# A change to a kernel

A Trainium2 kernel in raw Bass. Each change is traced through the code before it is run; then its result is given, and at the end why.

## The inputs

From the reference program:

~~~python
D_MODEL = 1024
BATCH = 1
SEQ = 1024
DEPTH = 1
CHUNK = 64
D_MLSTM = D_MODEL // 2
D_POOL = D_MODEL - D_MLSTM
N_HEADS = 4
HEAD_DIM = D_MLSTM // N_HEADS
CONV_WIDTH = 4
POOL_WINDOWS = (2, 4, 8, 16)
N_POOL_GROUPS = len(POOL_WINDOWS)
POOL_GROUP_DIM = D_POOL // N_POOL_GROUPS
N_EXPERT_GROUPS = 4
EXPERTS_PER_GROUP = 8
N_EXPERTS = N_EXPERT_GROUPS * EXPERTS_PER_GROUP
TOP_K = 2
D_EXPERT = D_MODEL // 2
MOE_BLOCK = 128
EPS = 1e-6
COL_U = 0
COL_V = COL_U + D_MLSTM
COL_O = COL_V + D_MLSTM
COL_I = COL_O + D_MLSTM
COL_F = COL_I + N_HEADS
COL_P = COL_F + N_HEADS
IN_COLS = COL_P + D_POOL
N_MIXERS = 3
N_HEADS_2 = 16
HEAD_DIM_2 = D_MODEL // N_HEADS_2
Q_BLOCK = 128
SG_CHUNK = 128
SG_WIDTH = D_MODEL
SG_GROUPS = 8
SG_GROUP_DIM = SG_WIDTH // SG_GROUPS
CONV_WIDTH_2 = 31
D_FF = 4 * D_MODEL
N_A = (DEPTH + 2) // N_MIXERS
N_B = (DEPTH + 1) // N_MIXERS
N_C = DEPTH // N_MIXERS
_drawn_inputs = setup_inputs
def setup_inputs(seed=0):
    out = dict(first_inputs(seed))
    for name, value in second_inputs(seed + 1).items():
        if name != "x":
            out[name + "_2"] = value
    return out
def setup_inputs(seed=0):
    import zlib
    import numpy as np
    out = dict(_drawn_inputs(seed))
    spreads = {}
    factors = {'b_igate': 200.0,
     'mlstm_norm_g': 3.845,
     'b_pool': 3.77,
     'b_router_group': 4.393,
     'b_router_expert': 4.141,
     'final_g': 2.733,
     'norm_mix_2': 7.982,
     'fox_q_norm_2': 8.0,
     'fox_k_norm_2': 8.0,
     'norm_mlp_2': 8.0}
    for name, (base, spread) in spreads.items():
        noise = np.random.default_rng([zlib.crc32(name.encode()), seed]).standard_normal(out[name].shape)
        drawn = base * np.exp(spread * noise) if base else spread * noise
        out[name] = jnp.asarray(drawn.astype(out[name].dtype))
    for name, factor in factors.items():
        out[name] = (out[name] * factor).astype(out[name].dtype)
    return out
~~~

## The kernel

This version passes the check below. Parts that the changes do not touch are left out, as marked.

~~~python
from contextlib import ExitStack
import concourse.bass as bass
from concourse import mybir
F32 = mybir.dt.float32
F32R = mybir.dt.float32r
I32 = mybir.dt.int32
U32 = mybir.dt.uint32
BF16 = mybir.dt.bfloat16
ALU = mybir.AluOpType
ACT = mybir.ActivationFunctionType
X = mybir.AxisListType.X
P = 128
S = 1024
# ... lines 14 to 16 left out
HALF = 512
EPS = 1e-6
SHIFT_A, SCALE_A, GATE_A, SHIFT_F, SCALE_F, GATE_F = range(6)
NEG = -3.0e38
# ... lines 21 to 24 left out
NE = 32
EG = 4
EPG = NE // EG
NG = EG + NE
# ... lines 29 to 32 left out
HF = 16
DH = 64
PAIRS = HF // 2
# ... lines 36 to 38 left out
def build(nc, a, out):
    top = ExitStack()
    with top:
# ... lines 42 to 45 left out
            def sem(name):
                sems.append(nc.alloc_semaphore(name))
                return sems[-1]
# ... lines 49 to 54 left out
        bank = [psum[:, i, :] for i in range(8)]
# ... lines 56 to 78 left out
        with ExitStack() as xs:
# ... lines 80 to 92 left out
            idb = sbuf(xs, "ident_bf16", [P, P], BF16)
            cm = sbuf(xs, "causal_bf16", [P, P], BF16)
            x_rest = nc.alloc_sbuf_tensor_at("first_residual_rows", [P, TT - 2, D], F32, offset=204288)
            phase(moe, x1_dram, normed_dram, moe_dram, late, rows_i, gate2, w_qkv, idb, cm, picks, chosen, first_raw, first_in, masks, x_rest)
            phase(attention, x1_dram, moe_dram, x2_dram, f_dram, heads_dram, late, rows_i, gate2, w_qkv, idb, cm, stored, gated, grow, o_ahead, w_ahead, picks, shift_parts, x_rest, free=False)
        phase(fox_out_mlp, place, x2_dram, heads_dram, x3_dram, parts, stored, gated, grow, o_ahead, w_ahead, out)
def mixer(nc, a, sbuf, sem, psum, bank, ident, ones, mhalf, mods, x1_dram, normed_dram, moe_dram, rows_dram, chosen, picks, first_raw, first_in, masks):
# ... lines 100 to 104 left out
    with ExitStack() as ctx:
# ... lines 106 to 132 left out
        wr = sbuf(ctx, "w_router", [P, KT, NG])
        br = sbuf(ctx, "b_router", [1, NG])
# ... lines 135 to 164 left out
        s_sq, s_e, s_rs, s_sc, s_tr, s_hh, s_hl = [sem("y_" + n) for n in
            ("square", "eps", "rstd", "scaled", "turned", "h_high", "h_low")]
# ... lines 167 to 179 left out
        qT, qs, uw, st, hn, bp = [half[:, n, :] for n in (0, 1, 2, 5, 6, 7)]
# ... lines 181 to 201 left out
        c_den, c_rc, c_sq, c_se, c_rs, c_cf, c_hn, c_h, c_t1, c_y, c_bp = [sem("r_" + n) for n in
            ("den", "recip", "square", "eps", "rstd", "factor", "hn", "turned", "gated", "y", "skip")]
        n_x1, n_sq, n_e, n_rs, n_sc, n_xn, n_tr, n_ht, n_lg, n_lc, n_gain, n_ch = [sem("norm_" + n) for n in
            ("x1", "square", "eps", "rstd", "scaled", "normed", "turned", "hT", "logits", "copied", "gain", "choice")]
# ... lines 206 to 222 left out
        def chunk(c):
            return slice(c * P, (c + 1) * P)
# ... lines 225 to 227 left out
        with nc.Block() as block:
            @block.sync
            def _(sp):
# ... lines 231 to 291 left out
                for n in range(NT):
                    if n + 2 < NT:
                        weights(n + 2)
                    if n == 0:
# ... lines 296 to 301 left out
                        sp.dma_start(wr[:, :, EG:NG], a["w_router_expert"][0].rearrange("(p k) n -> p k n", k=KT)).then_inc(d_router, 16)
                        sp.dma_start(br[:, 0:EG], a["b_router_group"]).then_inc(d_router, 16)
                        sp.dma_start(br[:, EG:NG], a["b_router_expert"]).then_inc(d_router, 16)
# ... lines 305 to 372 left out
            def _(pool):
# ... lines 374 to 379 left out
                pool.memset(gl8[:], NEG).then_inc(z, 1)
                pool.iota(io[:], [[1, NE]], base=0, channel_multiplier=0, allow_small_or_imprecise_dtypes=True).then_inc(z, 1)
                pool.iota(fix[:], [[0, HM], [1, 16]], base=1, channel_multiplier=0, allow_small_or_imprecise_dtypes=True).then_inc(z, 1)
# ... lines 383 to 387 left out
                pool.affine_select(out=ident[:], in_=ident[:], compare_op=ALU.not_equal, fill=1.0, base=0,
                                   pattern=[[-1, P]], channel_multiplier=1).then_inc(idm, 1)
# ... lines 390 to 398 left out
                def decay_log(c):
# ... lines 400 to 405 left out
                    pool.affine_select(out=d, in_=d, compare_op=ALU.is_ge, fill=NEG, base=0,
                                       pattern=[[0, HM], [1, P]], channel_multiplier=-1).then_inc(c_dl, 1)
# ... lines 408 to 456 left out
                pool.affine_select(out=masks[1][:], in_=masks[1][:], compare_op=ALU.is_gt, fill=0.0, base=0,
                                   pattern=[[1, P]], channel_multiplier=-1)
            @block.scalar
            def _(act):
# ... lines 461 to 481 left out
                def evac(n, hf):
# ... lines 483 to 489 left out
                    at = slice(hf * HALF, (hf + 1) * HALF)
# ... lines 491 to 493 left out
                    elif kind == "p":
                        ins = act.activation(pp[:, m, at], src, ACT.Copy)
                    elif kind == "o":
# ... lines 497 to 651 left out
            def _(dve):
# ... lines 653 to 822 left out
                for i in range(TT + 3):
# ... lines 824 to 843 left out
                    if 1 <= i < TT:
# ... lines 845 to 848 left out
                        dve.tensor_tensor(qs, qT, inter, ALU.mult).then_inc(c_qs, 1)
# ... lines 850 to 869 left out
                    if 0 <= lg < TT:
                        dve.wait_ge(n_lg, lg + 1)
                        dve.tensor_copy(gl8[:, lg, 0:EG], bank[7][:, 0:EG]).then_inc(n_lc, 1)
                        dve.tensor_copy(lg_row[:], bank[7][:, EG:NG]).then_inc(n_lc, 1)
# ... lines 874 to 918 left out
            def _(pe):
# ... lines 920 to 937 left out
                def product(n, hf, ks=range(KT)):
                    at = slice(hf * HALF, (hf + 1) * HALF)
# ... lines 940 to 1051 left out
                def out_product(ks, mark):
                    for k in ks:
                        pe.wait_ge(o_wl, wo_ks.index(k) + 1)
                        for hf in range(2):
                            at = slice(hf * HALF, (hf + 1) * HALF)
# ... lines 1057 to 1065 left out
                for i in range(TT + 3):
# ... lines 1067 to 1095 left out
                    if 0 <= lg < TT:
# ... lines 1097 to 1099 left out
                        for k in range(KT):
                            pe.matmul(bank[7][:, 0:NG], hTt[:, k, :], wr[:, k, :], start=(k == 0), stop=False)
                        pe.matmul(bank[7][:, 0:NG], ones[0:1, :], br[:], start=False, stop=True).then_inc(n_lg, 1)
# ... lines 1103 to 1106 left out
                    if i < TT:
# ... lines 1108 to 1116 left out
                        for h in range(HM):
                            at = num[:, h // 2, h % 2, :]
                            ins = pe.matmul(at, by_head(st)[:, h, :], vaug[:, i, h, :], start=True, stop=i == 0)
                            if i >= 1:
                                ins = pe.matmul(at, by_head(qs)[:, h, :], state[:, h, :], start=False, stop=True)
# ... lines 1122 to 1153 left out
def moe(nc, a, sbuf, sem, psum, bank, ident, ones, mhalf, mods, x1_dram, normed_dram, moe_dram, late, rows_i, gate2, w_qkv, idb, cm, picks, chosen, first_raw, first_in, masks, x_rest):
    gl8, gm8, em8, oh, mem, io = chosen
    with ExitStack() as ctx:
# ... lines 1157 to 1168 left out
        with ExitStack() as c2:
# ... lines 1170 to 1240 left out
            def split_high(act, kind, n, s, par, halves=(0, 1)):
                act.wait_ge(ld[kind], n * 16 + 16)
                for c in halves:
                    if not isinstance(s, int) or s >= 2:
                        act.wait_ge(s_us, s * 2 + (c - 3))
                    half = slice(c * HW_, (c + 1) * HW_)
                    act.activation(wh[:, par, half], raw[kind][:, half], ACT.Copy).then_inc(s_wh, 1)
            def split_low(dve, kind, s, par, halves=(0, 1)):
                for c in halves:
                    dve.wait_ge(s_wh, s * 2 + (c + 1))
                    half = slice(c * HW_, (c + 1) * HW_)
                    dve.tensor_tensor(wl[:, par, half], raw[kind][:, half], wh[:, par, half].bitcast(F32), ALU.subtract).then_inc(s_wl, 1)
            with nc.Block() as block:
# ... lines 1254 to 1306 left out
                def _(pool):
                    pool.memset(onerow[:], 1.0).then_inc(t_c, 1)
                    pool.iota(part[:], [[0, 1]], base=0, channel_multiplier=P, allow_small_or_imprecise_dtypes=True).then_inc(t_c, 1)
                    pool.iota(iblk[:], [[P, MAXB]], base=0, channel_multiplier=0, allow_small_or_imprecise_dtypes=True).then_inc(t_c, 1)
                    pool.iota(tok[:], [[P, TT]], base=0, channel_multiplier=1, allow_small_or_imprecise_dtypes=True).then_inc(t_c, 1)
                    pool.iota(ipos[:], [[1, P]], base=0, channel_multiplier=0, allow_small_or_imprecise_dtypes=True).then_inc(t_c, 1)
                    pool.iota(iop[:], [[2 * P, MAXB // 2]], base=0, channel_multiplier=0, allow_small_or_imprecise_dtypes=True).then_inc(t_c, 1)
# ... lines 1314 to 1350 left out
                    pool.tensor_copy(idb[:], ident[:]).then_inc(t_cz, 1)
                    pool.wait_ge(t_cz, 2)
                    pool.affine_select(out=cf, in_=cf, compare_op=ALU.is_ge, fill=-NEG, base=0,
                                       pattern=[[-1, P]], channel_multiplier=1).then_inc(t_cz, 1)
                    pool.wait_ge(t_cz, 3)
                    pool.tensor_copy(cm[:], cf).then_inc(t_cz, 1)
# ... lines 1357 to 1367 left out
                def _(pe):
# ... lines 1369 to 1417 left out
                    def products(n, u, left):
# ... lines 1419 to 1431 left out
                        for j in range(JT):
                            if j % 2 == 0:
                                pe.wait_ge(s_wl, down_at(n, left) * 2 + (j // 2 + 1))
                            for hf in range(2):
                                at = slice(hf * HALF, (hf + 1) * HALF)
# ... lines 1437 to 1585 left out
        ins = pe.matmul(out.rearrange("p (j t) -> p j t", t=P), ident[:], ident[:].unsqueeze(1).to_broadcast([P, HALF // P, P]), start=True, stop=True)
# ... lines 1587 to 1592 left out
def attention(nc, a, sbuf, sem, psum, bank, ident, ones, mhalf, mods, x1_dram, moe_dram, x2_dram, f_dram, o_dram, late, rows_i, gate2, w, idb, cm, s_st, s_wg, grow, o_ahead, w_ahead, picks, shift_parts, x_rest):
    w_pk = a["fox_w_in_2"][0].rearrange("(p k) n -> p k n", k=KT)
    w_out = a["fox_w_out_2"][0]
    with ExitStack() as outer:
        hTh = sbuf(outer, "fox_hT_high", [P, KT, S], F32R)
        hTl = sbuf(outer, "fox_hT_low", [P, KT, S], F32R)
        with ExitStack() as c2:
            W3 = 3 * P
            QUADS = TT // 2
            NG = PAIRS * 2 * QUADS
# ... lines 1603 to 1606 left out
            wf = sbuf(c2, "w_forget", [P, KT, HF])
            fb = sbuf(c2, "forget_bias", [HF, 1])
            lz = sbuf(c2, "forget_logits", [P, TT, HF])
            fr = sbuf(c2, "forget_rows", [HF, 2, HALF])
            stat = sbuf(c2, "join_stat", [P, TT, 4])
            last = sbuf(c2, "forget_last", [HF, 1])
            qs = [sbuf(c2, "q_stacked_even", [P, 2, S], F32R)]
            kh = [sbuf(c2, "k_high_twice_even", [P, 2, S], F32R)]
            kl = [sbuf(c2, "k_low_even", [P, 2, S], F32R)]
            va = sbuf(c2, "v_high_low", [P, 2, TT, 4 * DH], F32R)
            qk = sbuf(c2, "qk_rows", [P, 4, 2 * P])
            sq = sbuf(c2, "qk_square", [P, 2, 2 * P])
            ss = sbuf(c2, "qk_sums", [P, 2, 8])
            F = late[:, 0:2 * S].rearrange("p (h s) -> p h s", h=2)
            pe_ = late[:, 2 * S:2 * S + 11 * P]
            po_ = late[:, 2 * S + 11 * P:2 * S + 26 * P]
            o = late[:, 2 * S + 26 * P:3 * S + 26 * P]
            gq = sbuf(c2, "qk_gain", [P, 3])
            mn = sbuf(c2, "row_min", [P, 4])
            rs = sbuf(c2, "row_sum", [P, 4])
            results = [nc.alloc_sbuf_tensor_at(f"result{u}", [P, 2, D], F32, offset=at) for u, at in enumerate((196096, 181600, 157024))]
            z_first = nc.alloc_sbuf_tensor_at("final_rows", [P, 2, D], F32, offset=148832)
            junk = nc.alloc_sbuf_tensor_at("squares", [P, D], F32, offset=165216)
            qs.append(sbuf(c2, "q_stacked_odd", [P, 2, S], F32R))
            kh.append(sbuf(c2, "k_high_twice_odd", [P, 2, S], F32R))
            kl.append(sbuf(c2, "k_low_odd", [P, 2, S], F32R))
            pTh = sbuf(c2, "probsT_high", [P, 2, HALF], F32R)
            pTl = sbuf(c2, "probsT_low", [P, 2, HALF], F32R)
            rows = (slice(0, DH), slice(DH, P))
            final, fgain = [late[:, n * D:(n + 1) * D] for n in range(1, 3)]
            shift_cols = late[:, 6 * D:6 * D + 32 + KT]
            xr = [late[:, (4 + t) * D:(5 + t) * D] if t < 2 else x_rest[:, t - 2, :] for t in range(TT)]
            zr = [z_first[:, 0, :], z_first[:, 1, :], late[:, 0:D], *xr[0:TT - 3]]
            s_mg, s_x2, s_z, s_sq1, s_sq2, s_v1, s_v2, s_rt = [sem("j_" + n) for n in
                ("first_result", "second_residual", "final_scaled", "square", "squares", "eps", "second_eps", "rstd")]
            s_xn, s_tr, s_hh, s_hl, s_xo, s_kz = [sem("j_" + n) for n in ("normed", "turned", "high", "low", "out", "zeroed")]
            s_ct, s_ch, s_cl = sem("j_shift_turned"), sem("j_shift_high"), sem("j_shift_low")
            s_g = [[sem(f"j_gather{k}{u}") for u in range(3)] for k in range(2)]
            s_xs = [sem(f"j_store{t}") for t in range(TT)]
            s_wf, s_wfh, s_wfl, s_lz, s_ft, s_fx, s_fa, s_fe, s_fl, s_fm, s_fs, s_fst = [sem("v_" + n) for n in
                ("wforget", "high", "low", "logits", "turned", "rows", "abs", "exp", "ln", "log_forget", "sums", "stored")]
            s_la = sem("v_last")
            turned = [psum[:, b:b + 2, :].rearrange("p b (k t) -> p (b k) t", t=P) for b in (0, 2)]
            s_gain, s_gn, s_c = sem("a_gain"), sem("a_gain_scaled"), sem("a_consts")
            s_w, s_wh, s_wl = sem("a_w_loaded"), sem("a_w_high"), sem("a_w_low")
            s_pj, s_raw, s_vh, s_vl = sem("a_projected"), sem("a_qk_rows"), sem("a_v_high"), sem("a_v_low")
            s_sq, s_ss, s_e, s_rq, s_qn = sem("a_square"), sem("a_sums"), sem("a_eps"), sem("a_rstd"), sem("a_qk_normed")
            s_lg, s_add, s_ex, s_rc, s_p = sem("a_logits"), sem("a_forgotten"), sem("a_exp"), sem("a_recip"), sem("a_probs")
# ... lines 1655 to 1660 stand in the diff
                for b in range(blocks if 0 <= n < NG else 0):
                    y_block[n, b] = len(y_block)
                    z_block[n, b] = len(z_block) + len(z_batch)
            def number_batch(m):
                if 0 <= m < NB:
                    z_batch[m] = len(z_block) + len(z_batch)
            for m in range(3):
                number_batch(m)
            for n in heads:
                number(n - 1, 4)
                number(n, 1)
                number_batch(n // 2 + 3)
                number(n + 1, 2)
                number(n + 2, 3)
                number_batch(n // 2 + 4)
            def where(n):
                i, r = divmod(n, 2 * QUADS)
                return i, r // QUADS, r % QUADS
            def probs(n, u):
                g = n % QUADS
                buf = po_ if g % 2 else pe_
                width = (2 * g + 1 + u) * P
                start = 0 if u == 0 else (7 * P if g % 2 else 5 * P)
                return buf[:, start:start + width]
            with nc.Block() as block:
                @block.sync
                def _(sp):
                    def weights(m):
                        i, c = divmod(m, 2)
                        if m >= 1:
                            sp.wait_ge(s_wl, m)
                        for g in range(3):
                            sp.dma_start(w[:, :, g * P:(g + 1) * P], w_pk[:, 4 * c:4 * c + 4, g * D + i * P:g * D + (i + 1) * P]).then_inc(s_w, 16)
                    def forget(i, h):
                        if i >= 1:
                            sp.wait_ge(s_add, 16 * (i - 1) + 8 * h + 8)
                        sp.dma_start(F[:, h, :], f_dram[2 * i + h:2 * i + h + 1, :].to_broadcast([P, S])).then_inc(s_f[h], 16)
                    def forget_half(c):
                        at = slice(c * HALF, (c + 1) * HALF)
                        sp.wait_ge(s_fs, c + 1)
                        sp.dma_start(f_dram[:, at], fr[:, 1, :]).then_inc(s_fst, 16)
                        sp.wait_ge(s_fst, 16 * c + 16)
                        if c == 0:
                            sp.wait_ge(s_z, TT)
                            sp.wait_ge(s_xs[2], 16)
                        for h in range(2):
                            sp.dma_start(F[:, h, at], f_dram[h:h + 1, at].to_broadcast([P, HALF])).then_inc(s_f[h], 16)
                    def store(t):
# ... lines 1709 to 1713 left out
                    sp.dma_start(wf[:], w_pk[:, :, 3 * D:3 * D + HF]).then_inc(s_wf, 16)
# ... lines 1715 to 1725 left out
                    forget_half(1)
                    store(7)
                    weights(4)
                    for i in range(PAIRS):
                        if i + 1 < PAIRS:
                            forget(i + 1, 0)
                            forget(i + 1, 1)
                        for m in (2 * i + 5, 2 * i + 6):
                            if m < 2 * PAIRS:
                                weights(m)
                        if i == PAIRS - 1:
                            sp.wait_ge(s_pj, 2 * NT)
                            sp.dma_start(grow[:], mods[6 + GATE_A:7 + GATE_A, :].to_broadcast([P, D])).then_inc(s_wa, 16)
                            for k in range(6):
                                sp.dma_start(w_ahead[k][:], w_out[k * P:(k + 1) * P, :]).then_inc(s_wa, 16)
                            sp.wait_ge(s_st, 16 * (PAIRS - 1))
                            for k in range(7):
                                sp.dma_start(o_ahead[k][:], o_dram[k * P:(k + 1) * P, :]).then_inc(s_ah, 16)
                        sp.wait_ge(s_o, 8 * i + 8)
                        sp.dma_start(o_dram[i * P:(i + 1) * P, :], o[:]).then_inc(s_st, 16)
                    sp.wait_ge(s_ah, 112)
                @block.gpsimd
                def _(pool):
                    def gather(t):
                        if t >= 3:
                            pool.wait_ge(s_x2, t - 2)
                        for k in range(2):
                            pool.indirect_dma_start(results[t % 3][:, k, :], None, moe_dram,
                                                    bass.IndirectOffsetOnAxis(ap=rows_i[:, k, t:t + 1], axis=0)).then_inc(s_g[k][t % 3], 16)
                    def rstd(t):
                        pool.wait_ge(s_sq2, t + 1)
                        pool.tensor_scalar(stat[:, t, 2:3], stat[:, t, 0:1], EPS, EPS * EPS, ALU.mult, ALU.add).then_inc(s_v1, 1)
                        pool.tensor_scalar(stat[:, t, 0:1], stat[:, t, 0:1], 1.0, EPS, ALU.mult, ALU.add).then_inc(s_v1, 1)
                        pool.wait_ge(s_v1, 2 * t + 2)
                        pool.tensor_tensor(stat[:, t, 1:2], stat[:, t, 1:2], stat[:, t, 2:3], ALU.add).then_inc(s_v2, 1)
                        pool.wait_ge(s_v2, t + 1)
                        pool.tensor_tensor(stat[:, t, 2:4], stat[:, t, 0:2], mhalf[:].to_broadcast([P, 2]), ALU.pow).then_inc(s_rt, 1)
                    def root(m):
                        if not 0 <= m < NB:
                            return
                        pool.wait_ge(s_ss, m + 1)
                        pool.tensor_scalar(ss[:, m % 2, :], ss[:, m % 2, :], 1.0 / DH, EPS, ALU.mult, ALU.add).then_inc(s_e, 1)
                        pool.wait_ge(s_e, m + 1)
                        pool.tensor_tensor(ss[:, m % 2, :], ss[:, m % 2, :], mhalf[:].to_broadcast([P, 8]), ALU.pow).then_inc(s_rq, 1)
                    def clear_even():
                        pool.wait_ge(s_sq2, TT)
                        pool.memset(kl[0][:].bitcast(F32), 0.0).then_inc(s_c, 1)
                    def clear_odd():
                        for t in range(TT):
# ... lines 1775 to 1780 stand in the diff
                    gather(3)
                    rstd(0)
                    gather(4)
                    rstd(1)
                    gather(5)
                    rstd(2)
                    gather(6)
                    rstd(3)
                    gather(7)
                    rstd(4)
# ... lines 1791 to 1810 stand in the diff
                        if t == 0:
                            pe.wait_ge(s_cl, 1)
                        if t >= 2:
                            pe.wait_ge(s_hl, t - 1)
                        for hf in range(2):
                            pe.matmul(bank[2 * (t % 2) + hf], shift_parts[:], picks[:, hf * HALF:(hf + 1) * HALF], start=True, stop=False)
                        pe.wait_ge(s_xn, t + 1)
                        for k in range(KT):
                            ins = pe.matmul(turned[t % 2][:, k, :], xr[t][:, k:D:KT], ident[:], start=False, stop=k % 4 == 3, is_transpose=True)
                        ins.then_inc(s_tr, 1)
                    def turn_forget(c):
                        pe.wait_ge(s_lz, 4 * c + 4)
                        if c >= 1:
                            pe.wait_ge(s_fx, c)
                        for t in range(4):
                            ins = pe.transpose(bank[7][0:HF, t * P:(t + 1) * P], lz[:, 4 * c + t, :], ident[:])
                        ins.then_inc(s_ft, 1)
                    def project(q, ks):
                        if not 0 <= q < NT:
                            return
                        i, t = divmod(q, TT)
                        at = slice(t * P, (t + 1) * P)
                        cols = W3 + HF if i == 0 else W3
                        if i == 0:
                            pe.wait_ge(s_hl, t + 1)
                            pe.wait_ge(s_wfl, 1)
                        for k in ks:
                            if k == 0 and q >= 1:
                                pe.wait_ge(s_raw, q)
                                pe.wait_ge(s_vl, q)
                            if k % 4 == 0:
                                pe.wait_ge(s_wl, 2 * i + k // 4 + 1)
                            ins = split_mm(pe, bank[4][:, 0:cols], (hTh[:, k, at], hTl[:, k, at]), (wh[:, k, 0:cols], wl[:, k, 0:cols]), k == 0, k == KT - 1)
                            if k % 4 == 3:
                                ins.then_inc(s_pj, 1)
                    def logits(n, u):
                        if not 0 <= n < NG:
                            return
                        i, h, g = where(n)
                        t, j = 2 * g + u, 2 * n + u
                        b = 2 * (j % 2)
                        if j == 0:
                            pe.wait_ge(s_hl, TT)
                        if u == 0:
                            pe.wait_ge(s_hi, z_batch[4 * i + g] + 1)
                            pe.wait_ge(s_lo, z_batch[4 * i + g] + 1)
                        if j >= 2:
                            pe.wait_ge(s_add, j - 1)
                        width = (t + 1) * P
                        at = slice(t * P, width)
# ... lines 1861 to 1868 stand in the diff
                            return
                        i, h, g = where(n)
                        z = z_block[n, b]
                        if (n, b) in filled:
                            pe.wait_ge(s_raw, NT)
                            pe.wait_ge(s_vl, NT)
                            keep_busy(pe, bank[4], ident, filled[n, b])
                        if z >= 2:
                            pe.wait_ge(s_hi, z - 1)
                            pe.wait_ge(s_lo, z - 1)
                        if b == 0:
                            pe.wait_ge(s_p, 2 * n + 2)
                        for s in (2 * b, 2 * b + 1):
                            for u in range(2):
                                if s > 2 * g + u:
                                    continue
                                at = (s % 2) * 2 * P + (u * P if s <= 2 * g else 0)
                                ins = pe.transpose(bank[5 + z % 2][:, at:at + P], probs(n, u)[:, s * P:(s + 1) * P], ident[:])
                        ins.then_inc(s_t, 1)
                    def weigh(n, b):
                        if not 0 <= n < NG:
                            return
                        i, h, g = where(n)
                        y = y_block[n, b]
                        half = (n % 2) * 2 * P
                        if b == 0 and n >= 1:
                            pe.wait_ge(s_o, n)
                        if b == 0 and n == 0:
                            pe.wait_ge(s_fx, 2)
                        pe.wait_ge(s_lo, z_block[n, b] + 1)
                        for s in (2 * b, 2 * b + 1):
                            v = va[:, i % 2, s, 2 * DH * h:2 * DH * (h + 1)]
                            if s <= 2 * g:
                                out_, at = bank[7][:, half:half + 2 * P], slice((s % 2) * 2 * P, (s % 2 + 1) * 2 * P)
                            else:
                                out_, at = bank[7][:, half + P:half + 2 * P], slice(2 * P, 3 * P)
                            pe.matmul(out_, v, pTh[:, y % 2, at], start=s == 0, stop=False)
                            ins = pe.matmul(out_, v, pTl[:, y % 2, at], start=False, stop=s == 2 * g + 1)
                        ins.then_inc(s_pv, 1)
                    def turn_batch(m):
                        if not 0 <= m < NB:
                            return
                        z = z_batch[m]
                        if z >= 2:
                            pe.wait_ge(s_hi, z - 1)
                            pe.wait_ge(s_lo, z - 1)
                        pe.wait_ge(s_qn, m + 1)
                        for x in range(2):
                            for u in range(2):
# ... lines 1918 to 2043 left out
                    for n in range(3 * QUADS, NG + QUADS, QUADS):
# ... lines 2045 to 2081 left out
                    pe.wait_ge(s_add, 2 * NG)
                    keep_busy(pe, bank[0], ident, 2)
                @block.scalar
                def _(act):
# ... lines 2086 to 2092 left out
                    def exp(n, u):
                        if not 0 <= n < NG:
                            return
                        j = 2 * n + u
                        act.wait_ge(s_add, j + 1)
                        act.activation(probs(n, u), probs(n, u), ACT.Exp, scale=-1.0, bias=mn[:, j % 4:j % 4 + 1],
                                       accum_out=rs[:, j % 4:j % 4 + 1]).then_inc(s_ex, 1)
                    def high_probs(n, b):
                        if not 0 <= n < NG:
                            return
                        z, y = z_block[n, b], y_block[n, b]
                        width = HALF if b < n % QUADS else 3 * P
# ... lines 2105 to 2109 left out
                        act.activation(pTh[:, y % 2, 0:width], bank[5 + z % 2][:, 0:width], ACT.Copy).then_inc(s_hi, 1)
                    def copy_out(n):
                        if not 0 <= n < NG:
                            return
                        i, h, g = where(n)
# ... lines 2115 to 2119 left out
                    def rows_out(q):
# ... lines 2121 to 2128 left out
                        if i == 0:
                            act.activation(lz[:, t, :], bank[4][:, W3:W3 + HF], ACT.Copy).then_inc(s_lz, 1)
# ... lines 2131 to 2140 left out
                    def high_batch(m):
# ... lines 2142 to 2145 left out
                        at = slice(2 * c * P, 2 * (c + 1) * P)
# ... lines 2147 to 2156 left out
                        for h in range(2):
                            act.activation(qs[i % 2][rows[h], h, at], src[rows[h], 0:2 * P], ACT.Copy, scale=gq[rows[h], 2:3])
# ... lines 2159 to 2183 left out
                    def high_forget():
                        act.wait_ge(s_wf, 32)
                        for m in range(2):
                            ins = act.activation(wh[:, 4 * m:4 * m + 4, W3:W3 + HF], wf[:, 4 * m:4 * m + 4, :], ACT.Copy)
# ... lines 2188 to 2330 left out
                    for n in range(3 * QUADS, NG + QUADS, QUADS):
# ... lines 2332 to 2335 left out
                        copy_out(n - 2)
                        high_probs(n - 1, 1)
                        exp(n, 0)
                        exp(n, 1)
                        high_probs(n - 1, 2)
                        high_probs(n - 1, 3)
                        rows_out(n + 7)
                        square(n // 2 + 3)
                        if fresh:
                            high_weights(2 * (n // TT + 1) + 1)
                        exp(n + 1, 0)
                        high_probs(n, 0)
                        copy_out(n - 1)
                        exp(n + 1, 1)
                        rows_out(n + 8)
                        high_batch(n // 2 + 3)
                        exp(n + 2, 0)
                        copy_out(n)
                        exp(n + 2, 1)
                        high_probs(n + 1, 0)
                        high_probs(n + 1, 1)
                        rows_out(n + 9)
                        square(n // 2 + 4)
                        copy_out(n + 1)
                        high_probs(n + 2, 0)
                        high_probs(n + 2, 1)
                        exp(n + 3, 0)
                        exp(n + 3, 1)
                        rows_out(n + 10)
                        high_probs(n + 2, 2)
                        high_batch(n // 2 + 4)
                @block.vector
                def _(dve):
                    def low_weights(m):
                        c = m % 2
                        dve.wait_ge(s_wh, m + 1)
                        dve.tensor_tensor(wl[:, 4 * c:4 * c + 4, 0:W3], w[:], wh[:, 4 * c:4 * c + 4, 0:W3].bitcast(F32), ALU.subtract).then_inc(s_wl, 1)
                    def forgotten(n, u):
                        if not 0 <= n < NG:
                            return
                        j = 2 * n + u
                        i, h, g = where(n)
                        width = (2 * g + u + 1) * P
                        if u == 0 and g == 0:
                            dve.wait_ge(s_f[h], 16 * (i + 2) if i >= 1 else 16)
                        if u == 0 and g == 2 and i == 0:
                            dve.wait_ge(s_f[h], 32)
                        if n >= 2 and u == 0:
                            dve.wait_ge(s_t, z_block[n - 2, (n - 2) % QUADS] + 1)
# ... lines 2385 to 2390 stand in the diff
                                                 1.0, -NEG, ALU.add, ALU.min, mn[:, j % 4:j % 4 + 1]).then_inc(s_add, 1)
                    def inverted(n, u):
                        if not 0 <= n < NG:
                            return
                        j = 2 * n + u
                        dve.wait_ge(s_ex, j + 1)
                        dve.reciprocal(rs[:, j % 4:j % 4 + 1], rs[:, j % 4:j % 4 + 1]).then_inc(s_rc, 1)
                    def share(n, u):
                        if not 0 <= n < NG:
                            return
                        j = 2 * n + u
                        dve.wait_ge(s_rc, j + 1)
                        dve.tensor_scalar(probs(n, u), probs(n, u), rs[:, j % 4:j % 4 + 1], None, ALU.mult).then_inc(s_p, 1)
                    def low_probs(n, b):
                        if not 0 <= n < NG:
                            return
                        z, y = z_block[n, b], y_block[n, b]
                        width = HALF if b < n % QUADS else 3 * P
                        dve.wait_ge(s_hi, z + 1)
                        dve.tensor_tensor(pTl[:, y % 2, 0:width], bank[5 + z % 2][:, 0:width], pTh[:, y % 2, 0:width].bitcast(F32), ALU.subtract).then_inc(s_lo, 1)
                    def add_out(n):
                        if not 0 <= n < NG:
                            return
                        i, h, g = where(n)
                        at = slice(2 * g * P, 2 * (g + 1) * P)
                        half = (n % 2) * 2 * P
                        dve.wait_ge(s_oc, n + 1)
                        dve.tensor_tensor(o[rows[h], at], o[rows[h], at], bank[7][rows[h], half:half + 2 * P], ALU.add).then_inc(s_o, 1)
                    def v_low(q):
                        if not 0 <= q < NT:
                            return
                        i, t = divmod(q, TT)
                        dve.wait_ge(s_vh, q + 1)
                        v = va[:, i % 2, t, :].rearrange("p (a d) -> p a d", d=DH)
                        dve.tensor_tensor(v[:, 1:3, :], bank[4][:, 2 * P:W3].rearrange("p (h d) -> p h d", d=DH), v[:, 0:4:3, :].bitcast(F32), ALU.subtract).then_inc(s_vl, 1)
                    def sums(m):
                        if not 0 <= m < NB:
                            return
                        dve.wait_ge(s_sq, m + 1)
                        if m >= 2:
                            dve.wait_ge(s_qn, m - 1)
                        dve.tensor_reduce(ss[:, m % 2, :], sq[:].rearrange("p t (x d) -> p (t x) d", d=DH), X, ALU.add).then_inc(s_ss, 1)
                    def normed(m):
                        if not 0 <= m < NB:
                            return
                        dve.wait_ge(s_rq, m + 1)
                        at = qk[:, 2 * (m % 2):2 * (m % 2) + 2, :].rearrange("p t (x d) -> p (t x) d", d=DH)
                        dve.tensor_tensor(at, at, ss[:, m % 2, :].unsqueeze(2).to_broadcast([P, 8, DH]), ALU.mult).then_inc(s_qn, 1)
                    def low_batch(m):
# ... lines 2440 to 2443 left out
                        at = slice(2 * c * P, 2 * (c + 1) * P)
# ... lines 2445 to 2450 left out
                        for h in range(2):
                            dve.scalar_tensor_tensor(qs[i % 2][rows[1 - h], h, at], src[rows[h], 0:2 * P], gq[rows[h], 2:3],
                                                     qs[i % 2][rows[h], h, at].bitcast(F32), ALU.mult, ALU.subtract)
                            ins = dve.scalar_tensor_tensor(kl[i % 2][rows[h], h, at], src[rows[h], 2 * P:HALF], gq[rows[h], 1:2],
# ... lines 2455 to 2474 left out
                    def forget_rows(c):
                        dve.wait_ge(s_ft, c + 1)
# ... lines 2477 to 2491 left out
                    def low_forget():
                        dve.wait_ge(s_wfh, 1)
                        for m in range(2):
                            ins = dve.tensor_tensor(wl[:, 4 * m:4 * m + 4, W3:W3 + HF], wf[:, 4 * m:4 * m + 4, :], wh[:, 4 * m:4 * m + 4, W3:W3 + HF].bitcast(F32), ALU.subtract)
                        ins.then_inc(s_wfl, 1)
# ... lines 2497 to 2713 left out
                    for n in range(3 * QUADS, NG + QUADS, QUADS):
# ... lines 2715 to 2729 left out
                        if n == NG:
# ... lines 2731 to 2769 left out
                        if n + QUADS == NG:
                            gated(0)
def fox_out_mlp(nc, a, sbuf, sem, psum, bank, ident, ones, mhalf, mods, place, x2_dram, o_dram, x3_dram, parts, s_st, s_wg, grow, o_ahead, w_ahead, out):
# ... lines 2773 to 2776 left out
    NCH = NB // 2
    NG = 4 * NCH
# ... lines 2779 to 2831 left out
    n_gain, n_sq, n_e, n_rs, n_sc, n_sh, n_t, n_tr, n_hi, n_lo = [sem("n_" + n) for n in
        ("gain", "square", "eps", "rstd", "scaled", "shifted", "sums", "turned", "high", "low")]
# ... lines 2834 to 2872 left out
        before = [b for b in range(c) if bank_of(b) == bank_of(c)]
        return before[-1] if before else None
    def unit_before(i):
        before = [b for b in range(i) if unit_bank[b] == unit_bank[i]]
# ... lines 2877 to 2879 left out
    def unit_dest(kind, t):
        at = slice(t * P, (t + 1) * P)
# ... lines 2882 to 2935 left out
    with nc.Block() as block:
        @block.sync
        def _(sp):
# ... lines 2939 to 2960 left out
            def load_parts(gc):
# ... lines 2962 to 2964 left out
                elif gc >= 1:
# ... lines 2966 to 2970 left out
            def load_quarters(gc):
# ... lines 2972 to 2974 left out
                elif gc >= 3:
                    sp.wait_ge(q_tl, split_count(gc - 1))
                elif gc >= 1:
# ... lines 2978 to 3051 left out
            for gc in range(3, NG):
# ... lines 3053 to 3075 left out
        def _(pool):
            def rstd(t):
                pool.wait_ge(n_sq, t + 1)
                pool.tensor_scalar(stat[:, t, 0:1], stat[:, t, 0:1], 1.0 / D, EPS, ALU.mult, ALU.add).then_inc(n_e, 1)
                pool.wait_ge(n_e, t + 1)
                pool.tensor_tensor(stat[:, t, 1:2], stat[:, t, 0:1], mhalf[:], ALU.pow).then_inc(n_rs, 1)
# ... lines 3082 to 3111 left out
            rstd(0)
            rstd(1)
            rstd(2)
            rstd(3)
            rstd(4)
# ... lines 3117 to 3120 left out
            rstd(5)
# ... lines 3122 to 3125 left out
            rstd(6)
# ... lines 3127 to 3134 left out
            rstd(7)
# ... lines 3136 to 3149 left out
        def _(pe):
            def mixed(j, b, k):
                t, hf = divmod(j, 2)
                th, rows, at = t // 4, slice(t % 4 * P, (t % 4 + 1) * P), slice(hf * HALF, (hf + 1) * HALF)
# ... lines 3154 to 3186 left out
            def product(n, p):
# ... lines 3188 to 3192 left out
                elif c < 4:
# ... lines 3194 to 3204 left out
            def chunk(gc):
                u, r, c = gc % 2, gc // NCH, gc % NCH
                for ij in range(halves(gc)):
                    pe.wait_ge(q_sl, split_count(gc) + ij + 1)
                    pe.wait_ge(q_tl, split_count(gc) + ij + 1)
                    for t in range(QT):
# ... lines 3211 to 3213 left out
                        elif c == 0 and (r, ij) == (1, 0):
                            pe.wait_ge(q_p1, t + 1)
                        elif c == 0 and (r, ij) == (1, 1):
                            pe.wait_ge(q_c11, t + 1)
                        elif c == 0 and (r, ij) == (2, 0):
                            pe.wait_ge(q_p5, t + 1)
                        elif c == 0 and (r, ij) == (2, 1):
                            pe.wait_ge(q_u2, t + 1)
                        elif c == 0 and r == 3:
                            pe.wait_ge(q_u3, t + 1)
                        rows = slice(t * P, (t + 1) * P)
# ... lines 3225 to 3300 left out
            for gc in range(NG):
                chunk(gc)
        @block.scalar
        def _(act):
# ... lines 3305 to 3320 left out
            def high_unit(kind, t, i):
# ... lines 3322 to 3324 left out
                elif kind in ("b22", "t3"):
# ... lines 3326 to 3334 left out
            def slot_free(c):
                if c >= 10:
                    act.wait_ge(s_mm, c - 9)
                elif slot_of(c) == 0:
                    act.wait_ge(s_ol, KT)
                elif 3 <= slot_of(c) <= 6:
                    act.wait_ge(s_m, NO)
                elif slot_of(c) == 7:
                    act.wait_ge(s_xst[1], 48)
                    act.wait_ge(n_sc, TT)
                elif slot_of(c) == 8:
                    act.wait_ge(s_al, made(order[0][6]))
                elif slot_of(c) == 9:
# ... lines 3348 to 3378 left out
            def high_hidden(gc, ij):
# ... lines 3380 to 3383 left out
                elif gc == 0:
# ... lines 3385 to 3388 left out
            def high_quarter(gc, ij):
# ... lines 3390 to 3396 left out
                elif gc == 0:
# ... lines 3398 to 3401 left out
            def high_chunk(gc):
                if gc >= NG:
# ... lines 3404 to 3491 left out
            for gc in range(2, NG + 1):
# ... lines 3493 to 3498 left out
        def _(dve):
# ... lines 3500 to 3512 left out
            def add_mix(t):
                dve.wait_ge(s_x[x_of(t)], 16 * sum(x_of(b) == x_of(t) for b in range(t + 1)))
                for hf in range(2):
                    j = 2 * t + hf
                    at = slice(hf * HALF, (hf + 1) * HALF)
# ... lines 3518 to 3553 left out
            def w_sums(n):
# ... lines 3555 to 3562 left out
                base = 5 + 4 * (n - 1)
                dve.tensor_tensor(ws[:, 0], a21, a22, ALU.add).then_inc(s_ws, 1)
                dve.wait_ge(s_ws, base + 1)
                dve.tensor_tensor(ws[:, 1], ws[:, 0], a11, ALU.subtract).then_inc(s_ws, 1)
                dve.tensor_tensor(ws[:, 2], a11, a21, ALU.subtract).then_inc(s_ws, 1)
                dve.wait_ge(s_ws, base + 2)
# ... lines 3569 to 3749 left out
            for gc in range(2, NG + 1):
                r, c = divmod(gc, NCH)
                if gc < NG:
# ... lines 3753 to 3795 left out
            for t in range(QT):
                dve.wait_ge(q_mm, span(NG - 1) + t + 1)
# ... lines 3798 to 3816 left out
~~~

## The check

Each version is built for the chip and then run in the instruction-level simulator with its race detector on. The run must end, and the outputs must be finite and agree with the reference within bounds. A version can fail by a data race, a semaphore race, a deadlock, NaN or inf, wrong values, a read of memory that it has not written, or a refusal by the build. The simulator fills memory that was never written with NaN and refuses most reads of bytes that still belong to an earlier tile.

## Change 1, to the kernel above

~~~diff
--- before.py
+++ after.py
@@ -1655,6 +1655,9 @@
             s_t, s_hi, s_lo, s_pv = sem("a_turned"), sem("a_turned_high"), sem("a_turned_low"), sem("a_pv")
             s_oc, s_o, s_ah, s_wa = sem("a_out_copied"), sem("a_out_added"), sem("a_ahead"), sem("a_w_ahead")
             s_f = [sem("a_F0"), sem("a_F1")]
+            future = wf[:].rearrange("p k h -> p (k h)")
+            plain = lz[:].rearrange("p t h -> p (t h)")
+            s_fu, s_pl, s_mk, s_un = sem("a_future"), sem("a_plain"), sem("a_masked"), sem("a_unmasked")
             heads = range(0, NG + QUADS, QUADS)
             z_block, z_batch, y_block = {}, {}, {}
             def number(n, blocks):
@@ -1775,6 +1778,35 @@
                             pool.wait_ge(s_xs[t], 16)
                         pool.wait_ge(s_tr, 6)
                         pool.memset(kl[1][:].bitcast(F32), 0.0).then_inc(s_kz, 1)
+                    def future_mask():
+                        pool.wait_ge(s_wfl, 1)
+                        pool.memset(future, 0.0).then_inc(s_fu, 1)
+                        pool.wait_ge(s_fu, 1)
+                        pool.affine_select(out=future, in_=future, compare_op=ALU.is_ge, fill=-NEG, base=0,
+                                           pattern=[[-1, P]], channel_multiplier=1).then_inc(s_fu, 1)
+                    def masked(n):
+                        if not 0 <= n < NG:
+                            return
+                        i, h, g = where(n)
+                        at = slice((2 * g + 1) * P, (2 * g + 2) * P)
+                        pool.wait_ge(s_f[h], 16 * (i + 2) if i >= 1 else 16 + 16 * (g // 2))
+                        if n == 0:
+                            pool.wait_ge(s_ft, 2)
+                            pool.wait_ge(s_fu, 2)
+                        elif g > 0:
+                            pool.wait_ge(s_un, n - n // QUADS)
+                        else:
+                            pool.wait_ge(s_mk, n)
+                        pool.tensor_copy(plain, F[:, h, at]).then_inc(s_pl, 1)
+                        pool.wait_ge(s_pl, n + 1)
+                        pool.tensor_tensor(F[:, h, at], plain, future, ALU.add).then_inc(s_mk, 1)
+                    def unmasked(n):
+                        if not 0 <= n < NG or n % QUADS == QUADS - 1:
+                            return
+                        i, h, g = where(n)
+                        at = slice((2 * g + 1) * P, (2 * g + 2) * P)
+                        pool.wait_ge(s_add, 2 * n + 2)
+                        pool.tensor_copy(F[:, h, at], plain).then_inc(s_un, 1)
                     gather(0)
                     gather(1)
                     gather(2)
@@ -1791,20 +1823,49 @@
                     root(0)
                     rstd(5)
                     rstd(6)
+                    rstd(7)
                     clear_even()
                     root(1)
-                    rstd(7)
+                    future_mask()
                     root(2)
                     root(3)
+                    masked(0)
+                    unmasked(0)
+                    masked(1)
+                    unmasked(1)
+                    masked(2)
+                    unmasked(2)
+                    root(4)
+                    masked(3)
                     clear_odd()
-                    root(4)
+                    masked(4)
+                    unmasked(4)
                     root(5)
+                    masked(5)
+                    unmasked(5)
+                    masked(6)
+                    unmasked(6)
                     root(6)
+                    masked(7)
+                    masked(8)
+                    unmasked(8)
+                    masked(9)
+                    unmasked(9)
                     root(7)
+                    masked(10)
+                    unmasked(10)
                     root(8)
+                    masked(11)
                     for n in range(3 * QUADS, NG + QUADS, QUADS):
+                        masked(n)
+                        unmasked(n)
                         root(n // 2 + 3)
+                        masked(n + 1)
+                        unmasked(n + 1)
+                        masked(n + 2)
+                        unmasked(n + 2)
                         root(n // 2 + 4)
+                        masked(n + 3)
                 @block.tensor
                 def _(pe):
                     def turn_rows(t):
@@ -1861,8 +1922,10 @@
                         for c in range(0, width, HALF):
                             m = min(HALF, width - c)
                             pe.matmul(bank[b + c // HALF][:, 0:m], qs[i % 2][:, h, at], kh[i % 2][:, h, c:c + m], start=True, stop=False)
-                            pe.matmul(bank[b + c // HALF][:, 0:m], qs[i % 2][:, h, at], kl[i % 2][:, h, c:c + m], start=False, stop=c + m < width)
-                        pe.matmul(bank[b + c // HALF][:, m - P:m], idb[:], cm[:], start=False, stop=True).then_inc(s_lg, 1)
+                            ins = pe.matmul(bank[b + c // HALF][:, 0:m], qs[i % 2][:, h, at], kl[i % 2][:, h, c:c + m], start=False, stop=u == 1 or c + m < width)
+                        if u == 0:
+                            ins = pe.matmul(bank[b + c // HALF][:, m - P:m], idb[:], cm[:], start=False, stop=True)
+                        ins.then_inc(s_lg, 1)
                     filled = {(NG - 7, 0): 1, (NG - 6, 2): 1, (NG - 5, 0): 1, (NG - 3, 0): 2, (NG - 2, 2): 1, (NG - 1, 0): 1}
                     def turn_probs(n, b):
                         if not 0 <= n < NG:
@@ -2385,6 +2448,10 @@
                         if j == 2:
                             dve.wait_ge(s_xs[3], 16)
                             dve.wait_ge(s_xs[4], 16)
+                        if u == 1:
+                            dve.wait_ge(s_mk, n + 1)
+                        elif g > 0:
+                            dve.wait_ge(s_un, n - n // QUADS)
                         dve.wait_ge(s_lg, j + 1)
                         b = 2 * (j % 2)
                         dve.tensor_tensor_reduce(probs(n, u), psum[:, b:b + 2, :].rearrange("p b n -> p (b n)")[:, 0:width], F[:, h, 0:width],
~~~

### Trace

1. The diff, hunk by hunk.
 - Names: `future` views `wf`, `plain` views `lz`, both flattened; four semaphores `s_fu`, `s_pl`, `s_mk`, `s_un`.
 - Pool functions: `future_mask`, `masked(n)`, `unmasked(n)`, which read and write block 2g+1 of `F[:, h, :]`.
 - Pool order: `rstd(7)` moves ahead of `clear_even`, `root(4)` ahead of `clear_odd`, and the mask calls are interleaved with the roots.
 - PE `logits`: the `idb`/`cm` matmul stays only for u == 0, and the stop flags change.
 - DVE `forgotten`: new waits on `s_mk` (u == 1) and `s_un` (u == 0, g > 0).

2. Shapes and legality. `wf` is [128, 8, 16] and `lz` is [128, 8, 16], so both views are [128, 128] fp32 and match `F[:, h, at]` with `at` 128 wide. All operands are SBUF, so the Pool engine's lack of a PSUM port does not matter. No space is added.

3. Mask value. `affine_select` with pattern -1 and channel multiplier 1 keeps 0 where p - col >= 0 and fills 3.0e38 elsewhere. The removed `cm` was built with the same compare, pattern and fill. DVE takes PSUM and `F` into `tensor_tensor_reduce` with `1.0, -NEG, ALU.add, ALU.min`, so a mask in `F` adds as the mask in PSUM did. 3.0e38 plus modest logits stays below fp32 max. `scale=-1.0` in the exp turns it to zero. The diagonal of u = 1 is block 2g+1, exactly the masked block.

4. PE groups. For g = 1, u = 1, width is 512: one chunk, and the `kl` matmul has stop True. For g = 3, u = 1, width 1024: chunk 0 stops by c + m < width, chunk 1 by u == 1. For u = 0 the last chunk stays open and the mask matmul closes it. `ins` carries `s_lg` once per j in both cases. The count is unchanged.

5. Can the u = 0 read see a masked block? u = 0 of g reads columns below (2g+1)P, and its own masked block begins there. The earlier block 2g-1 must be plain again: `dve.wait_ge(s_un, n - n // QUADS)`. For n = 1 that is 1; for n = 5 it is 4 (unmasked 0, 1, 2, 4); for n = 63 it is 48 (16 heads of 3). Each equals the unmask of n-1. The u = 1 read then waits `s_mk` n+1. Both counts match their producers.

6. Reuse of `plain`. For g > 0 the copy into it follows `s_un` of the previous group, whose copy was its last reader. For g = 0, the previous group is g = 3 with no unmask, and `pool.wait_ge(s_mk, n)` covers its add. `s_pl` orders copy before add. The Pool page of the Trainium skill warns that consecutive Pool instructions are not ordered across cores; these partitions map to the same core anyway, and waits are present.

7. First use of the borrowed buffers. `wf` is last read by `low_forget`, which increments `s_wfl` after waiting on the ACT part; `future_mask` waits `s_wfl` 1. `lz` is read by the two `turn_forget` transposes; masked(0) waits `s_ft` 2, and those follow every `s_lz`. Could the fixed-address tensors cover them? Taking the allocation order with `z_first` at 148832 and `results[2]` at 157024, those match qs even and kh even, with `wf` and `lz` allocated before them. The early loads into them would also have clashed in the passing kernel.

8. The `F` reloads. `forget(i, h)` waits `s_add` for all 8 adds of that head. The head's final Pool accesses are masked(g = 3) and unmasked(g = 2); DVE waits for both before its last adds, so the DMA comes after them. Pool then waits 16*(i+2) on `s_f[h]`: 48 for i = 1, which is 32 from the two halves plus 16. For i = 0, blocks 1 and 3 lie in the first half (16), blocks 5 and 7 in the second (32). The 16 thresholds are those DVE already uses per head.

9. Moved Pool work. `clear_even` and `rstd(7)` both wait `s_sq2` 8, so swapping them costs nothing. `clear_odd` now comes after masked(3), so after add 6 and `root(4)`. Its consumer is the pair-1 `kl` fill, around batch 4, which ACT reaches after exp(3, 1) in the visible rhythm. No cycle appears there.

10. Deadlock in the steady loop. Pool does masked(12), unmasked(12), root(9), masked(13). `root(9)` needs `sums(9)`, fed by `square(9)`, which ACT issues after exp(12, 1); that agrees with unmasked(12) coming first. DVE must do `sums(9)` before forgotten(13, 1). ACT issues `square` before exp(13, 0), which suits this, but DVE lines 2715 to 2729 are left out. `root(10)` likewise sits between unmasked(14) and masked(15), as ACT's `square(n // 2 + 4)` sits between exp(14) and exp(15).

11. Deadlock in the opening. masked(0) waits `s_ft` 2 and follows root(3); both need all eight rows of pair 0. If DVE or ACT reached forgotten(0, 1) or exp(0, 1) before `rows_out(7)` or `sums(3)`, everything would stop. The prologue orders are left out. `weigh` of n = 0 waits `s_fx` 2, so the turn must come early. root(3) placed ahead of masked(0), and root(7) after unmasked(9), depart from the loop pattern, which fits an order matched to DVE's own prologue but is not proof.

12. The tail. SP loads `o_ahead` and `w_ahead` at the last pair after `s_pj` 2*NT, while `future` and `plain` are still live. Their addresses are left out. Together with `grow` they are 14 * 4 KiB = 56 KiB, which would fit the 64 KiB of dead `hTh`/`hTl`; nothing printed places them over `wf` or `lz`.

13. Weighing. Counts, masks, data ordering and operand rules all close. The riskiest new access is the Pool write of `F` beside DVE's reads, closed by `dve.wait_ge(s_mk, n + 1)` and `dve.wait_ge(s_un, n - n // QUADS)` for the reads that follow a Pool write, and by `pool.wait_ge(s_add, 2 * n + 2)` for the copy in `unmasked` that follows the u = 1 read. The remaining risk is a deadlock through an unprinted engine order in the prologue, then a late overlap with the ahead loads. The forecast is a pass.

Verdict before the run: it passes the check (chance of passing: 68 in 100).

### Result

The version passed the check. It also gave the right result on a Trainium2 chip.

## Why change 1 passed

A near version failed with a data race:

~~~text
RaceCondition: Single-core race (core 0)
WRITE(forget_logits) without proper synchronization with prior op READ(forget_logits) which is Pool instruction #350, but this WRITE is only synchronized with Pool instructions through #349.
Prior Instruction I-6381 :  PL TensorTensor wait:S[a_plain]>=4 out=[dt.float32@late_rows_set+896:[[6400, 128], [1, 128]]] in=[dt.float32@forget_logits_set:[[128, 128], [1, 128]], dt.float32@w_forget_set:[[128, 128], [1, 128]]] op=AluOpType.add  update:S[a_masked]++1
[cut]
~~~

From that version to this one:

~~~diff
--- before.py
+++ after.py
@@ -1794,6 +1794,8 @@
                             pool.wait_ge(s_ft, 2)
                             pool.wait_ge(s_fu, 2)
+                        elif g > 0:
+                            pool.wait_ge(s_un, n - n // QUADS)
                         else:
-                            pool.wait_ge(s_un, n - n // QUADS)
+                            pool.wait_ge(s_mk, n)
                         pool.tensor_copy(plain, F[:, h, at]).then_inc(s_pl, 1)
                         pool.wait_ge(s_pl, n + 1)
~~~

The tight spot is the single buffer `plain`, rewritten by every `masked(n)`. Its last reader differs by group. After g = 0, 1 or 2 it is the copy in `unmasked`, counted by `s_un`. After g = 3 `unmasked` returns early, so the last reader is the add in `masked` itself, counted only by `s_mk`.

The near version made every n above 0 wait `s_un` at `n - n // QUADS`. At n = 4 that is 3, already reached by unmasked(0), (1) and (2), so nothing covered the add of masked(3). The message names that add: a Pool TensorTensor waiting `S[a_plain]>=4` (n + 1 with n = 3), reading `forget_logits`, which `plain` views. The unsynchronized WRITE to it is likely the `tensor_copy` of masked(4). Here `pool.wait_ge(s_mk, n)` waits for 4, the increment of exactly that add; n = 5 returns to `s_un` 4.

The rule comes from the message: an earlier Pool instruction on the same queue must be covered by a wait or an explicit drain before a later write like this `tensor_copy`, which reads `F` and not `plain`, overwrites its input. The Trainium skill agrees that consecutive Pool instructions are not a barrier between Q7 cores. On DVE, `s_mk` n + 1 and the `s_un` wait order the reads of `F`. This version also gave the right result on the chip; the near version on a chip is not run.

The trace in hindsight. The forecast was right. Step 6 decided it: it separated g > 0, where `s_un` covers the last reader of `plain`, from g = 0, where `pool.wait_ge(s_mk, n)` covers the add of g = 3. The near version broke on that very distinction. The counts in steps 5 and 8 recompute: 1, 4 and 48 on `s_un`, and 48 on `s_f[h]` for i = 1. Steps 7, 9, 10, 11 and 12 leaned in part on left-out engine orders or addresses. The passing run settles the deadlock doubts of 10 and 11 for the simulator, and shows no clash of `future` or `plain` with the ahead loads; the chip run ended with the right result as well.

To carry over. When one scratch buffer is reused across loop trips and some trips skip the step that releases it, check for each kind of trip that the wait before the rewrite counts the actual last reader, and test the threshold at the first trip after a skipped release.
